# Pacing of the deferred FFN-norm scaling and transposes of the second sequence half inside the first half's gate/up loop

A Trainium2 kernel in Tile, reviewed for correctness before it was run.

## The reference

~~~python
import math
import jax, jax.numpy as jnp
from jax import lax
import numpy as np
D_MODEL = 1024
BATCH = 1
SEQ = 2048
DEPTH = 1
HG_HEADS = 4
HG_KDIM = 128
HG_VDIM = 128
HG_WIDTH = HG_HEADS * HG_KDIM
CHUNK = 32
LRU_WIDTH = 512
LRU_BLOCKS = 8
LRU_BLOCK_DIM = LRU_WIDTH // LRU_BLOCKS
CONV_WIDTH = 4
LRU_C = 8.0
D_MIX = HG_WIDTH + LRU_WIDTH
D_IN = 4 * HG_WIDTH + 2 * LRU_WIDTH
D_FF = -(-8 * D_MODEL // (3 * 256)) * 256
EPS = 1e-6
kernel_name = 'hybrid_hgrn2_rglru_parallel_heads'
def rms_norm(x, w):
    xf = x.astype(jnp.float32)
    y = xf * lax.rsqrt(jnp.mean(xf * xf, axis=-1, keepdims=True) + EPS)
    return (y * w.astype(jnp.float32)).astype(x.dtype)
def hgrn2_mix(q, f_logit, i, g, lb, norm_w):
    B, S, _ = q.shape
    out_dtype = q.dtype
    qf = jax.nn.silu(q.astype(jnp.float32))
    f = lb + (1.0 - lb) * jax.nn.sigmoid(f_logit.astype(jnp.float32))
    log_f = jnp.log(f)
    k = 1.0 - f
    v = i.astype(jnp.float32)
    n_chunks = S // CHUNK
    def to_chunks(t, d):
        return t.reshape(B, n_chunks, CHUNK, HG_HEADS, d).transpose(1, 0, 3, 2, 4)
    qc, kc, gc, vc = to_chunks(qf, HG_KDIM), to_chunks(k, HG_KDIM), to_chunks(log_f, HG_KDIM), to_chunks(v, HG_VDIM)
    causal = jnp.tril(jnp.ones((CHUNK, CHUNK), dtype=bool))
    def step(state, xs):
        q_, k_, lg, v_ = xs
        b = jnp.cumsum(lg, axis=-2)
        b_last = b[..., -1:, :]
        q_dec = q_ * jnp.exp(b)
        k_dec = k_ * jnp.exp(-b)
        scores = jnp.where(causal, jnp.einsum('bhtk,bhsk->bhts', q_dec, k_dec), 0.0)
        o = jnp.einsum('bhts,bhsv->bhtv', scores, v_) + jnp.einsum('bhtk,bhkv->bhtv', q_dec, state)
        k_state = k_ * jnp.exp(b_last - b)
        new_state = jnp.exp(b_last)[..., 0, :, None] * state + jnp.einsum('bhsk,bhsv->bhkv', k_state, v_)
        return new_state, o
    state0 = jnp.zeros((B, HG_HEADS, HG_KDIM, HG_VDIM), jnp.float32)
    _, o = lax.scan(step, state0, (qc, kc, gc, vc))
    o = o.transpose(1, 0, 3, 2, 4).reshape(B, S, HG_HEADS, HG_VDIM)
    o = o * lax.rsqrt(jnp.mean(o * o, axis=-1, keepdims=True) + EPS) * norm_w.astype(jnp.float32)
    o = o * jax.nn.silu(g.astype(jnp.float32).reshape(B, S, HG_HEADS, HG_VDIM))
    return o.reshape(B, S, HG_WIDTH).astype(out_dtype)
def rglru_mix(xb, gate_b, conv_w, conv_b, wa, ba, wx, bx, a_param):
    B, S, W = xb.shape
    out_dtype = xb.dtype
    x_pad = jnp.pad(xb, ((0, 0), (CONV_WIDTH - 1, 0), (0, 0)))
    xc = conv_b + sum(x_pad[:, tap:tap + S] * conv_w[tap] for tap in range(CONV_WIDTH))
    xc = xc.astype(jnp.float32)
    xblk = xc.reshape(B, S, LRU_BLOCKS, LRU_BLOCK_DIM)
    r = jax.nn.sigmoid(jnp.einsum('bsnd,nde->bsne', xblk, wa.astype(jnp.float32)).reshape(B, S, W) + ba)
    ig = jax.nn.sigmoid(jnp.einsum('bsnd,nde->bsne', xblk, wx.astype(jnp.float32)).reshape(B, S, W) + bx)
    log_a = -LRU_C * r * jax.nn.softplus(-a_param.astype(jnp.float32))
    a = jnp.exp(log_a)
    b_in = jnp.sqrt(-jnp.expm1(2.0 * log_a)) * (ig * xc)
    def combine(lhs, rhs):
        a1, b1 = lhs
        a2, b2 = rhs
        return a1 * a2, a2 * b1 + b2
    _, h = lax.associative_scan(combine, (a, b_in), axis=1)
    y = h * jax.nn.gelu(gate_b.astype(jnp.float32), approximate=True)
    return y.astype(out_dtype)
def setup_inputs(seed: int = 0) -> dict:
    key = jax.random.key(seed)
    ks = jax.random.split(key, 20)
    f32 = jnp.float32
    nrm = lambda k, shape, scale: (jax.random.normal(k, shape, f32) * scale)
    s_lru = jax.random.uniform(ks[12], (DEPTH, LRU_WIDTH), f32, 0.9, 0.999) ** (1.0 / LRU_C)
    return {
        'x': nrm(ks[0], (BATCH, SEQ, D_MODEL), 1.0),
        'mix_norm_w': 1.0 + nrm(ks[1], (DEPTH, D_MODEL), 0.02),
        'w_in': nrm(ks[2], (DEPTH, D_MODEL, D_IN), D_MODEL ** -0.5),
        'hg_lb': nrm(ks[3], (DEPTH + 1, HG_WIDTH), 0.5),
        'hg_norm_w': 1.0 + nrm(ks[4], (DEPTH, HG_VDIM), 0.02),
        'conv_w': nrm(ks[5], (DEPTH, CONV_WIDTH, LRU_WIDTH), CONV_WIDTH ** -0.5),
        'conv_b': nrm(ks[6], (DEPTH, LRU_WIDTH), 0.02),
        'lru_wa': nrm(ks[7], (DEPTH, LRU_BLOCKS, LRU_BLOCK_DIM, LRU_BLOCK_DIM), LRU_BLOCK_DIM ** -0.5),
        'lru_ba': nrm(ks[8], (DEPTH, LRU_WIDTH), 0.02),
        'lru_wx': nrm(ks[9], (DEPTH, LRU_BLOCKS, LRU_BLOCK_DIM, LRU_BLOCK_DIM), LRU_BLOCK_DIM ** -0.5),
        'lru_bx': nrm(ks[10], (DEPTH, LRU_WIDTH), 0.02),
        'lru_a': jnp.log(s_lru) - jnp.log1p(-s_lru),
        'w_out': nrm(ks[11], (DEPTH, D_MIX, D_MODEL), D_MIX ** -0.5),
        'ffn_norm_w': 1.0 + nrm(ks[13], (DEPTH, D_MODEL), 0.02),
        'w_gate_up': nrm(ks[14], (DEPTH, D_MODEL, 2 * D_FF), D_MODEL ** -0.5),
        'w_down': nrm(ks[15], (DEPTH, D_FF, D_MODEL), D_FF ** -0.5),
        'final_norm_w': 1.0 + nrm(ks[16], (D_MODEL,), 0.02),
    }
def reference(x, mix_norm_w, w_in, hg_lb, hg_norm_w, conv_w, conv_b, lru_wa, lru_ba,
              lru_wx, lru_bx, lru_a, w_out, ffn_norm_w, w_gate_up, w_down, final_norm_w):
    lb_all = jnp.cumsum(jax.nn.softmax(hg_lb.astype(jnp.float32), axis=0), axis=0)
    h = x
    for l in range(DEPTH):
        xn = rms_norm(h, mix_norm_w[l])
        proj = jnp.einsum('bsd,de->bse', xn, w_in[l])
        q, f_logit, i_v, g, lru_x, lru_gate = jnp.split(
            proj, [HG_WIDTH, 2 * HG_WIDTH, 3 * HG_WIDTH, 4 * HG_WIDTH, 4 * HG_WIDTH + LRU_WIDTH], axis=-1)
        o_hg = hgrn2_mix(q, f_logit, i_v, g, lb_all[l], hg_norm_w[l])
        o_lru = rglru_mix(lru_x, lru_gate, conv_w[l], conv_b[l], lru_wa[l], lru_ba[l],
                          lru_wx[l], lru_bx[l], lru_a[l])
        mixed = jnp.concatenate([o_hg, o_lru], axis=-1)
        h = h + jnp.einsum('bse,ed->bsd', mixed, w_out[l])
        hn = rms_norm(h, ffn_norm_w[l])
        gate, up = jnp.split(jnp.einsum('bsd,df->bsf', hn, w_gate_up[l]), 2, axis=-1)
        h = h + jnp.einsum('bsf,fd->bsd', jax.nn.silu(gate) * up, w_down[l])
    return rms_norm(h, final_norm_w)
_drawn_inputs = setup_inputs
def setup_inputs(seed=0):
    import zlib
    import numpy as np
    out = dict(_drawn_inputs(seed))
    spreads = {}
    factors = {'mix_norm_w': 3.557,
     'hg_norm_w': 6.789,
     'lru_ba': 29.469,
     'lru_bx': 26.912,
     'ffn_norm_w': 11.897,
     'final_norm_w': 8.159,
     'conv_b': 3.298}
    for name, (base, spread) in spreads.items():
        noise = np.random.default_rng([zlib.crc32(name.encode()), seed]).standard_normal(out[name].shape)
        drawn = base * np.exp(spread * noise) if base else spread * noise
        out[name] = __import__('jax').numpy.asarray(drawn.astype(out[name].dtype))
    for name, factor in factors.items():
        out[name] = (out[name] * factor).astype(out[name].dtype)
    return out
~~~

## The kernel before

This version passed the check below.

Parts that the change does not touch are left out, as marked.

~~~python
from contextlib import ExitStack
import concourse.bass as bass
import concourse.tile as tile
from concourse import mybir
from concourse._compat import with_exitstack
from concourse.masks import make_identity
F32 = mybir.dt.float32
F32R = mybir.dt.float32r
AF = mybir.ActivationFunctionType
ALU = mybir.AluOpType
P = 128
SEQ = 2048
D = 1024
KT = D // P
HEADS = 4
NU = 4
DFF = 2816
NF = DFF // P
EPS = 1e-6
T = 1024
CW = 512
NC = T // CW
TPC = CW // P
NTT = T // P
SUB = 32
NPAIR = NF // 2
C_LB0, C_LB1, C_CONVW, C_CONVB, C_BA, C_BX, C_A, C_NW, C_HN = 0, 4, 8, 24, 28, 32, 36, 40, 48
N_COLS = 49
@with_exitstack
def hybrid_layer(ctx: ExitStack, tc: tile.TileContext, x, x_t, norm_w, cols, w_in, gate_w, w_out, w_gu, w_down, out):
    nc = tc.nc
    const = ctx.enter_context(tc.tile_pool(name="const", bufs=1))
    sb = ctx.enter_context(tc.tile_pool(name="sb", bufs=1))
    small = ctx.enter_context(tc.tile_pool(name="small", bufs=2))
    psp = ctx.enter_context(tc.tile_pool(name="ps", bufs=4, space=bass.MemoryType.PSUM))
    dram = ctx.enter_context(tc.tile_pool(name="dram", bufs=1, space=bass.MemoryType.DRAM))
    def f(t):
        return t.bitcast(F32)
    def page(nm, dt=F32):
        return sb.tile([P, CW], dt, tag="pg", name=nm, bufs=16)
    def xin(nm):
        return sb.tile([P, CW], F32, tag="xin", name=nm, bufs=4)
    def block(nm, dt=F32R):
        return sb.tile([P, 4, CW], dt, tag="bt", name=nm, bufs=14)
    def wslot(nm, shape=(P, D)):
        return sb.tile(list(shape), F32R, tag="w", name=nm, bufs=9)
    def rawt(nm, shape=(P, D)):
        return sb.tile(list(shape), F32, tag="raw", name=nm, bufs=3)
    def late(nm):
        return sb.tile([P, CW], F32, tag="late", name=nm, bufs=5)
    def bank(nm):
        return psp.tile([P, CW], F32, tag="mm", name=nm)
    def aux(nm):
        return psp.tile([P, CW], F32, tag="aux", name=nm)
    ident = const.tile([P, P], F32, name="ident")
    make_identity(nc, ident)
    mask = const.tile([P, CW], mybir.dt.bfloat16, name="mask")
    nc.gpsimd.memset(mask, 1.0)
    nc.gpsimd.memset(mask.rearrange("p (n s) -> p n s", s=SUB)[:, :, 0:1], 0.0)
    keep = const.tile([P, SUB], mybir.dt.uint8, name="keep")
    tri = sb.tile([P, CW], F32, tag="pg", name="tri", bufs=16)
# ... lines 62 to 68 left out
    for i in range(2):
        s = const.tile([P, TPC, P], F32, name=f"sct{i}")
        nc.gpsimd.memset(s, 0.0)
        sc_t.append(s)
    carry = const.tile([P, 2, HEADS, P], F32, name="carry")
    nc.gpsimd.memset(carry[:, 0], 0.0)
    hist = const.tile([P, NU, 3], F32, name="hist")
    nc.gpsimd.memset(hist, 0.0)
    hst = const.tile([P, NU], F32, name="hst")
    nc.gpsimd.memset(hst, 0.0)
    v = nc.vector
    ones = const.tile([P, 1], F32, name="ones")
    nc.gpsimd.memset(ones, 1.0)
    tinies = const.tile([P, 17, 4], F32, name="tinies")
# ... lines 83 to 88 left out
    par = const.tile([P, N_COLS], F32, name="par")
    def parameters():
# ... lines 91 to 107 left out
        v.tensor_scalar(out=omlb, in0=lb, scalar1=-1.0, scalar2=1.0, op0=ALU.mult, op1=ALU.add)
        v.tensor_scalar(out=nomlb, in0=omlb, scalar1=-1.0, scalar2=None, op0=ALU.mult)
        za = par[:, C_A : C_A + 4]
        zabs, ze, zs, zs2, zp, zr, msp, nmsp = (tiny() for _ in range(8))
        v.tensor_scalar(out=zr, in0=za, scalar1=-1.0, scalar2=None, op0=ALU.mult)
        v.tensor_tensor(out=zabs, in0=za, in1=zr, op=ALU.max)
        nc.scalar.activation(out=ze, in_=zabs, func=AF.Exp, scale=-1.0)
        v.tensor_scalar(out=zr, in0=ze, scalar1=2.0, scalar2=None, op0=ALU.add)
        v.reciprocal(out=zr, in_=zr)
        v.tensor_tensor(out=zs, in0=ze, in1=zr, op=ALU.mult)
        v.tensor_tensor(out=zs2, in0=zs, in1=zs, op=ALU.mult)
        v.tensor_scalar(out=zp, in0=zs2, scalar1=1.0 / 15.0, scalar2=None, op0=ALU.mult)
        for c in (13.0, 11.0, 9.0, 7.0, 5.0, 3.0):
            v.scalar_tensor_tensor(out=zp, in0=zp, scalar=1.0 / c, in1=zs2, op0=ALU.add, op1=ALU.mult)
        v.scalar_tensor_tensor(out=zp, in0=zp, scalar=1.0, in1=zs, op0=ALU.add, op1=ALU.mult)
        v.tensor_scalar(out=zr, in0=za, scalar1=-1.0, scalar2=0.0, op0=ALU.mult, op1=ALU.max)
        v.scalar_tensor_tensor(out=zr, in0=zp, scalar=2.0, in1=zr, op0=ALU.mult, op1=ALU.add)
        v.tensor_scalar(out=msp, in0=zr, scalar1=8.0, scalar2=None, op0=ALU.mult)
        v.tensor_scalar(out=nmsp, in0=zr, scalar1=-8.0, scalar2=None, op0=ALU.mult)
        return lb, omlb, nomlb, msp, nmsp, gwh, gwl
    class Stream:
# ... lines 129 to 162 left out
    def rstd_of(parts, nm):
        ss = small.tile([P, 4], F32, tag="ss", name="ss_" + nm, bufs=6)
# ... lines 165 to 170 left out
        return rs
    def split(dst, src, scale=None):
        if scale is None:
            nc.scalar.copy(out=dst[0], in_=src)
            v.tensor_tensor(out=dst[1], in0=src, in1=f(dst[0]), op=ALU.subtract)
        else:
            nc.scalar.activation(out=dst[0], in_=src, func=AF.Copy, scale=scale)
            v.scalar_tensor_tensor(out=dst[1], in0=src, scalar=scale, in1=f(dst[0]), op0=ALU.mult, op1=ALU.subtract)
# ... lines 179 to 182 left out
    def transposed(tt, n, src, nm):
# ... lines 184 to 186 left out
        return ps.rearrange("p (k t) -> p k t", t=P)
    def transpose_in(dst, tt, n, src, nm, scale=None):
        split([dst[s][n][:, :, tt * P : (tt + 1) * P] for s in range(2)], transposed(tt, n, src, nm), scale)
    def feat_mm(w, xt, nm):
# ... lines 191 to 210 left out
    def hg_pre(h, psq, psf, nm):
# ... lines 212 to 234 left out
        eB = small.tile([P, TPC, 4], F32, tag="eB", name="eB" + nm)
        v.tensor_copy(out=eB, in_=eb.rearrange("p (n j s) -> p n j s", j=4, s=SUB)[:, :, :, SUB - 1])
        G = small.tile([P, TPC, 4], F32, tag="G", name="G" + nm)
# ... lines 238 to 244 left out
        QI, W = page("QI" + nm), page("W" + nm)
        qv, ev, nv, iv, wv = q5(sq), q5(eb), q5(nx), q5(QI), q5(W)
        X, Y, A, B = 0, 1, 0, 1
# ... lines 248 to 267 left out
    def hg_mid(h, c, st, vt, nm):
# ... lines 269 to 297 left out
        S = late("S" + nm)
# ... lines 299 to 304 left out
    def hg_post(h, st, vt, nm):
# ... lines 306 to 312 left out
        ss = small.tile([P, TPC], F32, tag="oss", name="oss" + nm)
        jk = late("ojk" + nm)
        for n in range(TPC):
            ns = slice(n * P, (n + 1) * P)
            nc.scalar.activation(out=jk[:, ns], in_=po[:, ns], func=AF.Square, scale=float(P) ** -0.5, accum_out=ss[:, n : n + 1])
        v.tensor_scalar(out=ss, in0=ss, scalar1=EPS, scalar2=None, op0=ALU.add)
        nc.gpsimd.tensor_tensor(out=ss, in0=ss, in1=mhalf, op=ALU.pow)
        v.tensor_tensor(
            out=vt[:, :, hs], in0=po.rearrange("p (n e) -> p n e", e=P), in1=ss.unsqueeze(2).broadcast_to([P, TPC, P]), op=ALU.mult
        )
    def lru_pre(u, psx, psg, nm):
        xp = sb.tile([P, CW + 4], F32, tag="pg", name="xp" + nm, bufs=16)
# ... lines 325 to 376 left out
    def load_x(half, c, tt, nm):
        r0 = half * T + c * CW + tt * P
        xs = []
        for n in range(2):
            p = xin(f"{nm}_{n}") if half == 0 and c == 0 else page(f"{nm}_{n}")
            nc.sync.dma_start(out=p, in_=x[r0 : r0 + P, n * CW : (n + 1) * CW])
            xs.append(p)
        return xs
    def norm_steps(half, c):
        o = half * T + c * CW
        box = {}
        def stat(tt):
# ... lines 389 to 393 left out
            ts = slice(tt * P, (tt + 1) * P)
            nc.gpsimd.tensor_scalar(out=dg[:, ts], in0=ident, scalar1=rs, scalar2=None, op0=ALU.mult)
            nc.tensor.matmul(pbc[:, ts], lhsT=ones.broadcast_to([P, P]), rhs=dg[:, ts], start=True, stop=True)
        def apply(k):
# ... lines 398 to 404 left out
            split([part(box["xn"], s, k) for s in range(2)], p)
        return box, [lambda tt=tt: stat(tt) for tt in range(TPC)], [lambda k=k: apply(k) for k in range(KT)]
    def tt_(out, a, b, op, e=None):
        (e or v).tensor_tensor(out=out, in0=a, in1=b, op=op)
    LET = dict(p1="a", p2="b", p3="c", p4="d", p5="e", p6="f", p7="g")
    ADD, SUB_, MUL = ALU.add, ALU.subtract, ALU.mult
    def acts(src, nm, direct):
# ... lines 412 to 428 left out
        def load(k):
            if k == 0:
                open_(("p1", "p5", "p6", "p7", "p2", "p3", "p4") if direct else ("p6", "p7", "p2"))
            b11, b12 = (xin(f"{t}{k}_{nm}") for t in ("b11_", "b12_"))
            b21, b22 = ((late if direct else page)(f"{t}{k}_{nm}") for t in ("b21_", "b22_"))
            for p, n, c in ((b11, 0, 0), (b12, 0, 1), (b22, 1, 1), (b21, 1, 0)):
                nc.sync.dma_start(out=p, in_=src[n][k, :, c * CW : (c + 1) * CW])
# ... lines 436 to 455 left out
        def rest(i):
            name = ("p3", "p4")[i]
            ops[name] = [block(f"act_{LET[name]}{s}_{nm}") for s in range(2)]
            for k in range(4):
                put(name, k, held[k][i])
        steps = [lambda: load(0)]
        for k in range(4):
            steps.append(lambda k=k: (one(k), load(k + 1) if k < 3 else None))
            steps.append(lambda k=k: two(k))
        if direct:
            return ops, steps, []
        return ops, [[lambda k=k: early(k) for k in range(4)], steps], [lambda: rest(0), lambda: rest(1)]
    ORDER = ("p1", "p5", "p6", "p7", "p2", "p3", "p4")
    class Sums:
        def __init__(self, src, nm):
            self.src, self.nm, self.op, self.raw, self.done = src, nm, {}, [None, None], set()
        def load(self, i):
            r = rawt(f"raw{i}_{self.nm}", (P, 2, CW))
            nc.sync.dma_start(out=r, in_=self.src[:, :, i * CW : (i + 1) * CW].rearrange("u p k -> p u k"))
            self.raw[i] = r
        def make(self, i):
            (a11, a21), (a12, a22) = ([r[:, u, :] for u in range(2)] if r is not None else (None, None) for r in self.raw)
            nm, name = self.nm, ORDER[i]
            if name == "p1":
# ... lines 480 to 491 left out
            elif name == "p3":
                x = late("s4" + nm)
                tt_(x, a12, self.s2, SUB_)
            else:
                x = a22
            w = wslot(f"wgu_{LET[name]}_{nm}", (P, 2, CW))
# ... lines 498 to 519 left out
    def ffn_up(half, bops, between=()):
        between = list(between)
        q0 = half * 2 * NPAIR
        for q in range(q0, q0 + 2 * NPAIR):
            _, j, m = quads[q]
            nm = f"{half}_{j}_{m}"
            s, nxt, nn = sums(q), sums(q + 1), sums(q + 2)
            mk = bank if m == 0 else aux
            b1, b3, b2, b4 = (mk(f"quad_{i}_{nm}") for i in "aefg")
            dst = dict(p1=b1, p5=b3, p6=b2, p7=b4, p2=b1, p3=b3, p4=b4)
            end = q == q0 + 2 * NPAIR - 1 and half == 0
            for i, name in enumerate(ORDER):
# ... lines 532 to 543 left out
                elif name == "p7":
# ... lines 545 to 547 left out
                    if m == 0:
                        nc.scalar.activation(out=e5, in_=e5, func=AF.Silu)
                        sg22 = e5
                    else:
                        tt_(e5, e5, sg22, MUL)
                        a22 = e5
                elif name == "p2":
                    if m == 0:
                        sg11 = page("sg11" + nm)
                        nc.scalar.activation(out=sg11, in_=b1, func=AF.Silu)
                    else:
                        tt_(sg11, sg11, b1, MUL)
                        a11 = sg11
                elif name == "p3":
                    tt_(e1, u2, b3, ADD)
                    if m == 0:
                        nc.scalar.activation(out=e1, in_=e1, func=AF.Silu)
                        sg12 = e1
                    else:
                        tt_(e1, e1, sg12, MUL)
                        a21 = e1
                else:
                    tt_(u2, u2, b4, ADD)
                    if m == 0:
                        nc.scalar.activation(out=u2, in_=u2, func=AF.Silu)
                        sg21 = u2
                    else:
                        tt_(u2, u2, sg21, MUL)
                        store(half, j, a11, u2, a21, a22)
                if nxt is not None and not end:
                    nxt.make(i)
                    nxt.done.add(i)
                if between:
                    between.pop(0)()
                if nn is not None and i in (0, 4) and quads[q + 2][0] == half:
                    nn.load(i // 4)
            made.pop(q)
# ... lines 585 to 602 left out
    def down_plain(half, c, fs, hp, extra):
        banks = [[(bank if n == 0 else aux)(f"pd{half}_{c}_{tt}_{n}") for n in range(2)] for tt in range(TPC)]
        ops = {}
        def ready(i):
# ... lines 607 to 638 left out
    def finish(half, g, hp):
        if g not in fin:
            fin[g] = wvec(2, f"wfin{half}_{g}") if g % TPC == 0 else fin[g - 1]
        r0 = half * T + g * P
        rs = rstd_of(hp, f"f{half}_{g}")
# ... lines 644 to 648 left out
    DORDER = ("p1", "p2", "p6", "p5", "p3", "p7", "p4")
    class Group:
        def __init__(self, half, j0, n):
            self.half, self.j0, self.n, self.nm = half, j0, n, f"{half}_{j0}"
            self.a, self.w, self.b, self.raws, self.t2 = {}, {}, None, {}, None
        def load(self):
            wv = w_down[2 * self.j0 : 2 * (self.j0 + self.n)].rearrange("(g u) p (n w) -> u n p g w", u=2, n=2)
# ... lines 656 to 670 left out
        def make(self, i, part):
# ... lines 672 to 680 left out
            if part < 2:
                x = {"p1": b[0, 0], "p2": b[1, 0], "p5": b[0, 0], "p3": b[1, 1], "p7": b[0, 1], "p4": b[1, 0]}.get(name, self.t2)
                split([self.w[name][s][:, k:m, :] for s in range(2)], x[:, k:m, :])
            else:
                split([t[:, 0 : m - k, :] for t in self.a[name][k // 2]], self.raws[i][k // 2][:, 0 : m - k, :])
            if part == 1:
                d, x, y = {
                    "p1": (b[0, 0], b[0, 1], b[0, 0]),
                    "p6": (b[0, 1], b[1, 1], b[0, 1]),
                    "p5": (b[1, 0], b[1, 0], self.t2),
                }.get(name, (None, None, None))
                if d is not None:
                    tt_(d[:, 0:n, :], x[:, 0:n, :], y[:, 0:n, :], SUB_)
    def down_quads(half, groups, hp, last):
        groups = [Group(half, j0, n) for j0, n in groups]
        seq = [(g, i) for g in groups for i in range(7)]
        def fetch(s):
            if s < len(seq):
                seq[s][0].fetch(seq[s][1])
        def make(s, part):
            if s < len(seq):
                seq[s][0].make(seq[s][1], part)
        u2 = {}
        groups[0].load()
        fetch(0)
        for q in range(4):
            make(0, q)
        fetch(1)
        for s, (gr, i) in enumerate(seq):
            name, nm = DORDER[i], gr.nm
            end = gr is groups[-1]
            if name in ("p1", "p5"):
                ma = [bank(f"pda{name[1]}_{tt}_{nm}") for tt in range(TPC)]
            elif name in ("p6", "p7"):
                mb = [aux(f"pdb{name[1]}_{tt}_{nm}") for tt in range(TPC)]
            ps_ = mb if name in ("p6", "p7", "p4") else ma
            a, w = gr.a.pop(name), gr.w.pop(name)
            first = name in ("p1", "p6", "p5", "p7")
            for tt in range(TPC):
                tsl = slice(tt * P, (tt + 1) * P)
                ps = ps_[tt]
                for q in range(gr.n):
                    ahi, alo = (a[q // 2][z][:, q % 2, tsl] for z in range(2))
                    whi, wlo = (w[z][:, q, :] for z in range(2))
                    for n, (x, y) in enumerate(((ahi, whi), (ahi, wlo), (alo, whi))):
                        nc.tensor.matmul(
                            ps, lhsT=x, rhs=y, start=first and q + n == 0, stop=q == gr.n - 1 and n == 2, skip_group_check=not first
                        )
                h00, h01 = hp[tt]
                h10, h11 = hp[TPC + tt]
                if name == "p1":
                    if tt not in u2:
                        u2[tt] = xin(f"u2_{tt}_{nm}")
                        nc.scalar.copy(out=u2[tt], in_=ps)
                    else:
                        tt_(u2[tt], u2[tt], ps, ADD)
                elif name == "p2":
                    tt_(h00, h00, ps, ADD)
                elif name == "p6":
                    tt_(u2[tt], u2[tt], ps, ADD)
                    if end:
                        for p in (h01, h10, h11):
                            tt_(p, p, u2[tt], ADD)
                elif name == "p5":
                    tt_(h11, h11, ps, ADD)
                elif name == "p3":
                    tt_(h01, h01, ps, ADD)
                    if end and last:
                        finish(half, tt, hp[tt])
                elif name == "p7":
                    tt_(h11, h11, ps, ADD)
                else:
                    tt_(h10, h10, ps, ADD)
                    if end and last:
                        finish(half, TPC + tt, hp[TPC + tt])
                make(s + 1, tt)
                if tt == 1:
                    fetch(s + 2)
            if name == "p5" and not end:
                groups[groups.index(gr) + 1].load()
    h_d = [[[dram.tile([P, CW], F32, name=f"h{i}_{g}_{n}") for n in range(2)] for g in range(NTT)] for i in range(2)]
    hn_d = [[dram.tile([4, P, T], F32, name=f"hn{i}_{n}") for n in range(2)] for i in range(2)]
    PLAIN = [(0, j) for j in range(8, NPAIR)]
    a_d = {0: {2 * j + u: [dram.tile([P, CW], F32, name=f"a{2 * j + u}_{c}") for c in range(2)] for _, j in PLAIN for u in range(2)}}
    ao_d = [{name: dram.tile([NPAIR, P, CW], F32, name=f"ao{i}_{name}") for name in ORDER} for i in range(2)]
    bops = {}
    for half in range(2):
        t0 = half * T
        if half == 0:
            xt = [norm_first()]
            ws.ahead(4)
            nb, stats, applies = norm_steps(0, 1)
            for f_ in stats:
                f_()
            later = []
            lb, omlb, nomlb, msp, nmsp, gwh, gwl = parameters()
        for c in range(NC):
            if c == 1 and half == 0:
                for f_ in applies:
                    f_()
                xt.append(nb["xn"])
            xn = xt[c]
            if c == 0:
                wv = ws.take(4)
                vts = []
            vt = block(f"v{half}_{c}", F32)
            vts.append(vt)
            for tt in range(TPC):
                ps = tok_mm(wv, xn, tt, f"pv{half}_{c}_{tt}")
                nc.scalar.copy(out=vt[:, tt, :], in_=ps)
                if later:
                    later.pop(0)()
        ys = [block(f"y{half}_{c}", F32) for c in range(NC)]
        pend = []
        def run_pending():
            for p in pend:
                p.pop(0)()
            pend[:] = [p for p in pend if p]
        for s in range(8):
            i = s // 2
            ws.ahead(2)
            wa, wb = ws.take(2)
            ws.ahead(2)
            for c in range(NC):
                nm = f"{half}_{s}_{c}"
                pa = feat_mm(wa, xt[c], "pa" + nm)
                run_pending()
                pb = feat_mm(wb, xt[c], "pb" + nm)
                if s % 2 == 0:
                    st = hg_pre(i, pa, pb, nm)
                    nxt = [
                        lambda i=i, st=st, c=c, nm=nm: hg_mid(i, c, st, vts[c], nm),
                        lambda i=i, st=st, c=c, nm=nm: hg_post(i, st, vts[c], nm),
                    ]
                else:
                    r = lru_pre(i, pa, pb, nm)
                    nxt = [lambda i=i, r=r, c=c, nm=nm: lru_post(i, *r, ys[c], nm)]
                pend.append(nxt)
        wg = ws.take(4)
        mixes = []
        for c in range(NC):
            for tt in range(TPC):
                ps = tok_mm(wg, xt[c], tt, f"pg{half}_{c}_{tt}")
                run_pending()
                sg = page(f"sg{half}_{c}_{tt}")
                nc.scalar.activation(out=sg, in_=ps, func=AF.Silu)
                v.tensor_tensor(out=vts[c][:, tt, :], in0=vts[c][:, tt, :], in1=sg, op=ALU.mult)
            mx = act_tile(f"mx{half}_{c}")
            for tt in range(TPC):
                transpose_in(mx, tt, 0, vts[c][:, tt, :], f"o{half}_{c}_{tt}", par[:, C_HN : C_HN + 1])
            for u in range(NU):
                split([part(mx, s, 4 + u) for s in range(2)], ys[c][:, u, :])
            mixes.append(mx)
        wffn = wvec(1, f"wffn{half}")
        if half == 0:
            boxes, steps = [], [[], []]
            for c in range(NC):
                nb, stats, applies = norm_steps(1, c)
                boxes.append(nb)
                steps[c] = stats + applies
        else:
            bops[0], steps, last = acts(hn_d[0], "0", False)
        hp = {}
        def scale_h(half, g, wffn, hp):
            rs = rstd_of(hp[g], f"hs{half}_{g}")
            for n in range(2):
                p = hp[g][n]
                v.scalar_tensor_tensor(out=p, in0=p, scalar=rs, in1=wffn[:, n * CW : (n + 1) * CW], op0=MUL, op1=MUL)
        def turn_h(half, g, hp):
            nm = f"hs{half}_{g}"
            for n in range(2):
                pt = transposed(g, n, hp[g][n], nm)
                q = late(f"ht{nm}_{n}")
                nc.scalar.copy(out=q.rearrange("p (k t) -> p k t", t=P), in_=pt)
                nc.sync.dma_start(
                    out=hn_d[half][n][:, :, g * P : (g + 1) * P].rearrange("k p t -> p k t"), in_=q.rearrange("p (k t) -> p k t", t=P)
                )
        later, turns = [], []
        for c in range(NC):
            todo = len(steps[c])
            for n in range(2):
                wo = ws.take(4)
                for tt in range(TPC):
                    g = c * TPC + tt
                    nm = f"h{half}_{g}_{n}"
                    xr = xin("xr" + nm)
                    nc.sync.dma_start(out=xr, in_=x[t0 + g * P : t0 + (g + 1) * P, n * CW : (n + 1) * CW])
                    ps = tok_mm(wo, mixes[c], tt, "po" + nm)
                    hp.setdefault(g, [None, None])[n] = page(nm)
                    v.tensor_tensor(out=hp[g][n], in0=xr, in1=ps, op=ALU.add)
                    nc.sync.dma_start(out=h_d[half][g][n], in_=hp[g][n])
                    if n == 1:
                        later.append(lambda half=half, g=g, wffn=wffn, hp=hp: scale_h(half, g, wffn, hp))
                        turns.append(lambda half=half, g=g, hp=hp: turn_h(half, g, hp))
                    if (n, c) != (1, 1):
                        if len(turns) > 2 or (n == 0 and turns):
                            turns.pop(0)()
                        if later:
                            later.pop(0)()
                    i = n * TPC + tt + 1
                    while steps[c] and todo - len(steps[c]) < -(-todo * i // 8):
                        steps[c].pop(0)()
                    if half == 1 and c == 1 and n == 1 and tt == 0:
                        sums_start(0)
                        sums(0).make(0)
                        sums(0).done.add(0)
        later = [lambda a=later, b=turns, i=i: ([a.pop(0)()] if a else 0, b.pop(0)() if i > 1 and b else 0) for i in range(7)]
        if half == 0:
            xt = [b["xn"] for b in boxes]
        else:
            first = sums(0)
            for i in range(1, 7):
                if i in (3, 5):
                    last.pop(0)()
                first.make(i)
                first.done.add(i)
            sums(1).load(0)
            sums(1).load(1)
    for half in range(2):
        ffn_up(half, bops[half], later if half == 0 else ())
        hp = residual(half)
        if half == 0:
            down_quads(0, ((0, 4), (4, 4)), hp, False)
            bops[1], steps, last = acts(hn_d[1], "1", True)
            extra = steps + last
            for c in range(NC):
                down_plain(0, c, range(16, NF), hp, extra)
            fin.clear()
            q = 2 * NPAIR
            sums_start(q)
            for i in range(7):
                sums(q).make(i)
                sums(q).done.add(i)
            sums(q + 1).load(0)
            sums(q + 1).load(1)
        else:
            down_quads(1, ((0, 4), (4, 4), (8, 3)), hp, True)
_INS = ["x", "x_t", "norm_w", "cols", "w_in", "gate_w", "w_out", "w_gu", "w_down"]
def _layout(i):
    import numpy as np
    a = {k: np.asarray(t) for k, t in i.items()}
    W = 512
    def by_rows(w):
        n = w.shape[1] // W
        w = w.reshape(4, 2, P, n, W).transpose(3, 0, 2, 1, 4)
        return w.reshape(n * 4, P, D)
    def by_cols(w):
        n = w.shape[1] // P
        return w.reshape(KT, P, n, P).transpose(2, 1, 0, 3).reshape(n, P, D)
    w = a["w_in"][0]
    q, f_, v_, g_, lx, lg = (w[:, j * W : (j + 1) * W] for j in range(6))
    units = [by_rows(v_)]
    for j in range(4):
        s = slice(j * P, (j + 1) * P)
        units += [by_cols(t[:, s]) for t in (q, f_, lx, lg)]
    units.append(by_rows(g_))
    def col(t):
        return t.reshape(-1, 4, P).transpose(2, 0, 1).reshape(P, -1)
    cols = [col(t) for t in (a["hg_lb"], a["conv_w"][0], a["conv_b"], a["lru_ba"], a["lru_bx"], a["lru_a"])]
    cols = np.concatenate(cols + [a["mix_norm_w"][0].reshape(KT, P).T, a["hg_norm_w"][0][:, None]], axis=1)
    gate_w = np.zeros((P, 2, NU, P), np.float32)
    for m, t in enumerate((a["lru_wa"][0], a["lru_wx"][0])):
        for b in range(8):
            o = (b % 2) * 64
            gate_w[o : o + 64, m, b // 2, o : o + 64] = t[b]
    return {
        "x": a["x"][0],
        "x_t": a["x"][0].T,
        "norm_w": np.stack([a["mix_norm_w"][0], a["ffn_norm_w"][0], a["final_norm_w"]]),
        "cols": cols,
        "w_in": np.concatenate(units, axis=0),
        "gate_w": gate_w.reshape(P, D),
        "w_out": by_rows(a["w_out"][0]),
        "w_gu": by_cols(a["w_gate_up"][0]),
        "w_down": a["w_down"][0].reshape(NF, P, D),
    }
def kernel(**inputs):
    import numpy as np
    import concourse.bacc as bacc
    from concourse.bass_utils import run_bass_kernel_spmd
    laid = _layout(inputs)
    nc = bacc.Bacc("TRN2", target_bir_lowering=False, num_devices=1, dynamic_dma_scratch_size=1024)
    arrays, args = {}, []
    for name in _INS:
        t = np.ascontiguousarray(laid[name])
        arrays["in_" + name] = t
        args.append(nc.dram_tensor("in_" + name, t.shape, mybir.dt.from_np(t.dtype), kind="ExternalInput").ap())
    o = nc.dram_tensor("out_h", (SEQ, D), mybir.dt.float32, kind="ExternalOutput").ap()
    with tile.TileContext(nc, schedule_with_timeline_sim=True) as tc:
        hybrid_layer(tc, *args, o)
    r = run_bass_kernel_spmd(nc, [arrays], core_ids=[0])
    return r.results[0]["out_h"].reshape(1, SEQ, D)
~~~

## The change

The last four row tiles of each half still need their FFN-norm scaling (`scale_h`) and their transpose to DRAM (`turn_h`) when the `w_out` loop ends. For the second half this work is handed to `ffn_up(0, ...)` as the `between` list, one entry per Strassen product. The change puts an empty step before each real entry of that list, so the work spreads over two quads instead of crowding the first. The first half's list, consumed in the eight-trip value-projection loop, keeps its old pacing.

~~~diff
--- before.py
+++ after.py
@@ -884,8 +884,9 @@
                         sums_start(0)
                         sums(0).make(0)
                         sums(0).done.add(0)
         later = [lambda a=later, b=turns, i=i: ([a.pop(0)()] if a else 0, b.pop(0)() if i > 1 and b else 0) for i in range(7)]
+        later = [f for a in later for f in ((lambda: None, a) if half else (a,))]
         if half == 0:
             xt = [b["xn"] for b in boxes]
         else:
             first = sums(0)
~~~

## The check

The check is the build for the chip, then a run in the instruction-level simulator with its race detector on. The run must end, and the outputs must be finite and agree with the reference within bounds. The ways it can end:

A. it passes
B. a data race: two accesses to the same memory (SBUF, PSUM or DRAM) that nothing orders, a PSUM bank conflict among them
C. a semaphore race: a wait that different increments can meet, or an increment or clear that is not ordered with a wait and can change what the wait sees
D. deadlock or hang: instructions wait on each other for ever, whether the build finds the cycle, the simulator stops, or the run times out
E. NaN or inf turns up in an output or on the way
F. wrong values: finite, but they differ from the reference by more than the check allows
G. a read of memory that was never written or still holds another tile's data, or an access out of bounds
H. the build refuses the kernel: no space, an operand or instruction that the hardware rules do not allow, or a check of the builder such as low-precision accumulation
I. the chip stops the program with an error

## The review, before the run

**Does every deferred step still run?** After the `w_out` loop, `later` holds the scales for g=4..7 and `turns` the transposes for g=4..7. The trips with `(n, c) != (1, 1)` have already drained g=0..3.

The seven wrapped entries are s4; s5; s6+t4; s7+t5; t6; t7; nothing. For half 0 the new line yields `(a,)`, so seven entries meet eight pops in the `tok_mm(wv, ...)` loop, as before. For half 1 there are 14 entries. `ffn_up(0)` offers `if between: between.pop(0)()` 22 × 7 = 154 times, so none is left over. Real entries sit at odd indices, giving this order:
- q=0: i=1 s4, i=3 s5, i=5 s6+t4
- q=1: i=0 s7+t5, i=2 t6, i=4 t7, i=6 nothing

Each scale still precedes its own transpose.

**Python.** `(lambda: None, a)` is a two-element tuple. `a` is stored by value, so there is no late binding. The comprehension's `f` does not overwrite the outer helper `f(t)`. `half` is read while the list is built.

**DRAM order.** `turn_h` writes `hn_d[1]`. Its reader is `acts(hn_d[1], "1", True)`, called after `ffn_up(0)` and `down_quads(0, ...)`. All writes still come earlier in code, and Tile tracks the DRAM tiles. The in-place scale of `hp[g][n]` still follows its store to `h_d[1]`, which `residual(1)` reads much later.

**PSUM slots, the least trusted place.** The move puts t5, t6 and t7 into a quad with m=1, whose products use `aux`. The body of `transposed` is not shown, so both tags must work.
- If it uses `aux` (4 slots): after p1 only b1 is live. After p6, b1 and b3 are live, plus b2 at most. After p2, b3 and b4 are live, plus b1 or b2 at most. `turn_h` evacuates each transpose before starting the next, so it needs one slot at a time. The peak is at most 4.
- If it uses `mm`: in q=1 the q=0 banks have been consumed. At q=0 i=5, b4 and at most one more are live.

b1, b3 and b4 stay open across p1/p2, p5/p3 and p7/p4 while transposes run. Those land in other banks. The Trainium skill's page "PSUM — Partial Sum Buffer" says a starting matmul clears written-bits only within its own bank, so the partial sums survive.

**Pages (16).** The `held` pages of `acts` are consumed by `last.pop(0)()` before `ffn_up`. Eight hp pages remain, falling to 6 at q=0 i=5, then 4, 2 and 0 at q=1 i=0, 2, 4. A quad visibly keeps about four pages (sg11, e1, e5, u2), and the m=1 quad adds three. That gives about 12 in q=0, 11 at the start of q=1 and about 10 after t5. `store` runs at q=1 i=6, when no hp page is left. Any pages used by the hidden `Sums` code still have room.

**`late` (5).** Each `ht` tile is written, sent by DMA and dead, so it adds one. `Sums.make` holds few `late` tiles at i=0, 2, 4 and 5. If u2 or e1 also lived there, q=1 would be tighter. However, a waiting tile is freed by work that does not depend on it.

**Lifetime of `wffn`.** Its last reader moves from q=0 i=3 to q=1 i=0. If it shares the `raw` or `w` slots, a prefetch may wait longer. s7 needs only its hp pages, its statistics and at most the tiles ordered before it, namely q=0's and q=1's first product. Those need `sums(1)`, which was loaded before `ffn_up`. No cycle closes.

**Numerics and reads.** No operand, shape, dtype or start flag changes. Every tile is still written before it is read, so the values are the same.

A: 94%, B: 0.5%, C: 0.5%, D: 3%, E: 0.3%, F: 0.7%, G: 0.5%, H: 0.4%, I: 0.1%

Forecast: A

## The result

The version passed the check. It also gave the right result on a Trainium2 chip.

## An earlier try

An earlier version of this change produced NaN or inf:

~~~text
NonfiniteError: hn0_0_132 has 32768 nan elements, 50%
~~~

From that version to this one:

~~~diff
--- before.py
+++ after.py
@@ -879,19 +879,19 @@
                             later.pop(0)()
                     i = n * TPC + tt + 1
                     while steps[c] and todo - len(steps[c]) < -(-todo * i // 8):
                         steps[c].pop(0)()
                     if half == 1 and c == 1 and n == 1 and tt == 0:
                         sums_start(0)
                         sums(0).make(0)
                         sums(0).done.add(0)
         later = [lambda a=later, b=turns, i=i: ([a.pop(0)()] if a else 0, b.pop(0)() if i > 1 and b else 0) for i in range(7)]
-        later = [f for a in later for f in (lambda: None, a)]
+        later = [f for a in later for f in ((lambda: None, a) if half else (a,))]
         if half == 0:
             xt = [b["xn"] for b in boxes]
         else:
             first = sums(0)
             for i in range(1, 7):
                 if i in (3, 5):
                     last.pop(0)()
                 first.make(i)
                 first.done.add(i)
~~~

## Why

**The pop budget of the first half's list.** The list built at the end of half 0 is consumed in half 1's value loop by `if later: later.pop(0)()`. That loop has NC × TPC = 2 × 4 = 8 trips. Afterwards `later, turns = [], []` drops anything left without complaint. The `w_out` loop leaves scales and transposes for g=4..7, so the seven entries are s4; s5; s6+t4; s7+t5; t6; t7; nothing. The last entry that matters is the sixth. With `(a,)` for half 0 all seven run within eight pops.

The earlier try settles this. It used `(lambda: None, a)` for both halves, making 14 entries for the same eight pops. Those pops ran four empty steps and s4, s5, s6+t4, s7+t5. The transposes t6 and t7 were discarded, so columns 768 to 1023 of both `hn_d[0]` tiles were never written.

`acts(hn_d[0], "0", False)` reads pieces `src[n][k, :, c * CW : (c + 1) * CW]` of 128 × 512 = 65536 elements. With c=1 the unwritten part is 256 of 512 columns, or 32768 elements. The message says exactly that: `hn0_0_132 has 32768 nan elements, 50%`. The build did not refuse the partly written tile, and the fault appeared only as NaN.

The second half's list was doubled in both versions, and the only difference between them is the `if half` choice. So the failure belongs to the half 0 list.

**The second half's list.** Its 14 entries meet `if between: between.pop(0)()` in `ffn_up(0, ...)`, which comes up 22 quads × 7 products = 154 times. All entries run by q=1, i=6. The flattening keeps the order, so each `scale_h` comes before its `turn_h`. Interleaving that swapped them would have transposed unscaled rows (not run).

**DRAM order.** `hn_d[1]` is read through `acts(hn_d[1], "1", True)`, which is created after `ffn_up(0)` and `down_quads(0, ...)`. The last write, t7 at q=1, i=4, is still earlier in code, so Tile has a write for each read to wait on.

**Slots.** The delayed transposes hold the `hp` pages longer, and three of the four (t5, t6, t7) run beside a quad with m=1, which uses `aux` banks. Each transpose is copied out by `nc.scalar.copy(...)` before the next in the code, so one PSUM slot at a time is enough. The clean build and run show that the slots of `pg`, `late` and both PSUM tags suffice. They do not show which tag `transposed` uses or how much room remains.

**Names and binding.** Inside the comprehension `f` is local, so the helper `f(t)`, used by `split`, is untouched. A plain `for f in ...` loop at that place would have rebound it (not run). `half` is evaluated while the list is built.

The evidence does not settle whether the new pacing is faster. It also does not show whether more empty steps would fit the page and PSUM slots.

## On a chip

A simulator pass alone is not a run with the chip's real timing between engines. The check's race detector does look for PSUM bank conflicts: the Trainium skill's page "PSUM — Partial Sum Buffer" says that two engines meeting in one bank and 32-partition quadrant raise an error, and that colliding reads return wrong data. Here the result shown says that this version also gave the right result on a Trainium2 chip. No timing is shown, so the effect of the new pacing on speed stays open.

## The review in hindsight

The forecast was right. The deciding step was the count: "For half 0 the new line yields `(a,)`, so seven entries meet eight pops", together with 14 entries against 154 pops for half 1. The earlier try shows that doubling the half 0 list as well fails at this count.

The review named "PSUM slots, the least trusted place" and gave the half 0 list's pop count one sentence, which was enough for this version, since the change leaves that list's entries as they were. It did not say that `later, turns = [], []` silently drops leftovers, nor how small the slack is: the sixth entry must run by the eighth pop, so at most two empty steps ahead of it would be harmless. The two consumers' trip counts, 8 against 154, were both visible in the code and mark the half 0 list as the one that padding can overflow.

The page counts ("about four pages") were estimates over left-out lines. The build bears out that the slots suffice, but not the exact figures.

## What to carry to other kernels

When deferred work sits in a list that a loop pops once per trip, count entries against trips for every consumer of that list, and check what happens to the remainder. A padding that fits one consumer can overflow another, and a reset of the list can then drop real work silently. Dropped producers need not cause a deadlock or a build error; in the run above they showed up as NaN in a partly written DRAM tile. The share of NaN, set against the shape of the piece read, tells how much of it was not written; the count of pops tells which producers are missing.
